# A change to a kernel

A Trainium2 kernel in raw Bass. Each change is traced through the code before it is run; then its result is given, and at the end why.

## The inputs

From the reference program:

~~~python
D_MODEL = 1024
BATCH = 1
SEQ = 128
DEPTH = 2
DEC_BATCH = 1
DEC_SEQ = 256
PAST_LEN = 128
GRID_W = 64
N_MIXERS = 2
N_SSD_LAYERS = (DEPTH + 1) // 2
N_GDN_LAYERS = DEPTH // 2
SSD_D_INNER = 2 * D_MODEL
SSD_HEADDIM = 64
SSD_HEADS = SSD_D_INNER // SSD_HEADDIM
SSD_GROUPS = 8
SSD_STATE = 128
SSD_CONV = 3
SSD_CHUNK = 128
SSD_XBC = SSD_D_INNER + 2 * SSD_GROUPS * SSD_STATE
SSD_IN = SSD_D_INNER + SSD_XBC + 2 * SSD_HEADS
GDN_K_HEADS = 8
GDN_V_HEADS = 16
GDN_HEAD_K = 128
GDN_HEAD_V = 128
GDN_QK = GDN_K_HEADS * GDN_HEAD_K
GDN_V = GDN_V_HEADS * GDN_HEAD_V
GDN_QKV = 2 * GDN_QK + GDN_V
GDN_CONV = 3
GDN_CHUNK = 64
GDN_IN = GDN_QKV + GDN_V + 4 * GDN_V_HEADS
D_FF = 2816
FFN_CONV = 3
DEEPNORM_ALPHA = (2.0 * DEPTH) ** 0.25
DEEPNORM_BETA = (8.0 * DEPTH) ** -0.25
LN_EPS = 1e-5
RMS_EPS = 1e-6
kernel_name = 'bidir_ssd_gdn_prefix_dit_step'
~~~

The reference program's inputs, by name, type and shape:

~~~text
x_prompt: float32 [1, 128, 1024]
x_sample: float32 [1, 256, 1024]
state_ssd_fwd: float32 [1, 1, 32, 64, 128]
state_ssd_bwd: float32 [1, 1, 32, 64, 128]
state_gdn_fwd: float32 [1, 1, 16, 128, 128]
state_gdn_bwd: float32 [1, 1, 16, 128, 128]
c: float32 [1, 1024]
c_ctx: float32 [1024]
w_ada: float32 [2, 1024, 6144]
b_ada: float32 [2, 6144]
ln_g: float32 [2, 2, 1024]
ln_b: float32 [2, 2, 1024]
ssd_w_in: float32 [1, 1024, 6208]
ssd_conv_w: float32 [1, 3, 4096]
ssd_conv_b: float32 [1, 4096]
ssd_dt_bias: float32 [1, 2, 32]
ssd_a_log: float32 [1, 2, 32]
ssd_d: float32 [1, 32]
ssd_norm_w: float32 [1, 2048]
ssd_w_out: float32 [1, 2048, 1024]
gdn_w_in: float32 [1, 1024, 6208]
gdn_conv_w: float32 [1, 3, 4096]
gdn_dt_bias: float32 [1, 2, 16]
gdn_a_log: float32 [1, 2, 16]
gdn_norm_w: float32 [1, 128]
gdn_w_out: float32 [1, 2048, 1024]
ffn_w_up: float32 [2, 1024, 5632]
ffn_conv_w: float32 [2, 3, 3, 2816]
ffn_conv_b: float32 [2, 2816]
ffn_w_down: float32 [2, 2816, 1024]
~~~

## The kernel

This version passes the check below. Parts that the changes do not touch are left out, as marked.

~~~python
from contextlib import ExitStack
import concourse.bass as bass
from concourse import mybir
F32 = mybir.dt.float32
F32R = mybir.dt.float32r
BF16 = mybir.dt.bfloat16
ALU = mybir.AluOpType
ACT = mybir.ActivationFunctionType
AX_X = mybir.AxisListType.X
P = 128
DEPTH = 2
D = 1024
DT = D // P
TOK = 384
# ... lines 15 to 18 left out
N_IN = 49
# ... lines 20 to 27 left out
ADA_T = 6 * DT
ALPHA = 4.0 ** 0.25
LN_EPS = 1e-5
RMS_EPS = 1e-6
SSD_H, SSD_P, SSD_G = 32, 64, 8
GDN_H, GDN_KH = 16, 8
TRI = 32
RAW = 4
ADA_1 = 2 * DT
ADA_2 = 2 * ADA_T - ADA_1
# ... lines 38 to 48 left out
class Idx:
    def __init__(self, base, i=None, step=0):
        self.base, self.i, self.step = base, i, step
    def __mul__(self, n):
        return Idx(self.base * n, self.i, self.step * n)
    def __add__(self, n):
        return Idx(self.base + n, self.i, self.step)
    @property
    def val(self):
        return self.base if self.i is None else self.i * self.step + self.base
    def mod(self, m):
        assert self.i is None or self.step % m == 0
        return self.base % m
    def div(self, m):
        assert self.i is None or self.step % m == 0
        return Idx(self.base // m, self.i, self.step // m)
def steps(eng, lo, hi, body):
    n = (hi - lo) // 4
    if n > 1:
        with eng.Fori(0, n) as i:
            for k in range(4):
                body(Idx(lo + k, i, 4))
        lo += 4 * n
    for k in range(lo, hi):
        body(Idx(k))
HEAD = 3
BACK_AT = tuple(range(11)) + (12, 14, 16, 17, 18)
# ... lines 76 to 80 left out
def trunk(nc, io):
    ctx = ExitStack()
    with ctx:
# ... lines 84 to 101 left out
        ada = put("ada", [P, 2, 48, 2], F32)
# ... lines 103 to 105 left out
        xr = put("xr", [P, DT, TOK], F32)
# ... lines 107 to 114 left out
        hhi = put("hhi", [P, DT, TOK], F32R)
# ... lines 116 to 119 left out
        head_w = tuple(put(f"head_{n}", [P, HEAD, KT_IN * P], F32R, at=free_at + a * HEAD * KT_IN * P * 4)
# ... lines 121 to 142 left out
        ps = ctx.enter_context(nc.psum_tensor("ps", [P, 8, 512], F32))
        order, raw_n, own_n, heads = [], 0, {"ada": 0, "split": 0}, 0
        taken = {}
        for name, kind, n, kt, src in (
                ("ada_first", "ada", ADA_1, KT_IN, io["w_ada"][0:ADA_1]),
                ("ssd_in", "split", N_IN, KT_IN, io["w_in"][0]),
                ("ada_rest", "ada", ADA_2, KT_IN, io["w_ada"][ADA_1:ADA_1 + ADA_2]),
                ("ssd_out", "split", N_OUT, KT_IN, io["w_out"][0]),
                ("up0", "split", 2 * FF_T, KT_IN, io["w_up"][0]), ("down0", "split", N_DOWN, KT_DOWN, io["w_down"][0]),
                ("gdn_in", "split", N_IN, KT_IN, io["w_in"][1]),
                ("gdn_out", "split", N_OUT, KT_IN, io["w_out"][1]),
                ("up1", "split", 2 * FF_T, KT_IN, io["w_up"][1]), ("down1", "split", N_DOWN, KT_DOWN, io["w_down"][1])):
            head = HEAD if name in ("up0", "gdn_in", "up1") else 0
            heads += head
            order.append(Phase(name, kind, n, kt, src, raw_n - head, own_n[kind], own_n[kind] - heads, head))
            for j in range(head, n):
                at = BACK_AT[j] if name in ("ssd_out", "down0", "gdn_out") else j
                taken[raw_n - head + at] = ("ada" if kind == "ada" else "lo", order[-1].own0 + j + 1 if kind == "ada"
                                            else order[-1].z0 + j + 1)
            if name in ("ssd_out", "down0", "gdn_out"):
                for j in range(HEAD):
                    taken[raw_n + HEAD_AT[j]] = ("head", heads + j + 1)
                raw_n += HEAD
# ... lines 166 to 169 left out
        BACKS = ("ssd_out", "down0", "gdn_out", "down1")
# ... lines 171 to 175 left out
        blk_done = sem("blk_done")
# ... lines 177 to 179 left out
        h_mod, h_hi, h_lo = sem("h_mod"), sem("h_hi"), sem("h_lo")
# ... lines 181 to 184 left out
        gate_done = sem("gate_done")
# ... lines 186 to 202 left out
        def raw_free(sp, at):
            if at >= RAW:
                kind, count = taken[at - RAW]
                sp.wait_ge({"ada": ada_used, "lo": lo_ready, "head": head_lo}[kind], count)
# ... lines 207 to 209 left out
        def load_block(sp, p, j):
            b = j + p.raw0
            if j.i is not None:
                sp.wait_ge(ada_used if p.kind == "ada" else lo_ready,
                           (j + ((p.own0 if p.kind == "ada" else p.z0) - RAW + 1)).val)
# ... lines 215 to 217 left out
        def load_first(sp, p):
            for k in range(RAW):
                load_block(sp, p, Idx(k))
        def load_rest(sp, p):
            lo = RAW + 2 * p.head
            for k in range(RAW if not p.head else p.head, lo):
                load_block(sp, p, Idx(k))
            steps(sp, lo, p.n, lambda j: load_block(sp, p, j))
        def load_back(sp, name, lo):
            p = phase[name]
            for j in range(lo, p.n):
                load_at(sp, p, j, p.raw0 + BACK_AT[j])
                if j >= 10 and j < 10 + HEAD:
                    load_at(sp, phase[NEXT[name]], j - 10, p.raw0 + HEAD_AT[j - 10])
        def split_hi(act, p, j):
            b, s, z = j + p.raw0, j + p.own0, j + p.z0
            if p.name in NEXT:
                b = Idx(p.raw0 + BACK_AT[j.base])
            early = p.head and j.i is None and j.base < p.head + SPL
            act.wait_ge(raw_in[b.mod(RAW)], ((b.div(RAW) + 1) * 16).val)
            act.wait_ge(blk_done, (s + (1 - HEAD if early else 1)).val)
            act.activation(whi[:, z.mod(SPL), 0:p.kt * P], raw[:, b.mod(RAW), 0:p.kt * P], ACT.Copy).then_inc(hi_ready, 1)
        def split_first(act, name):
            for k in range(2):
                split_hi(act, phase[name], Idx(k))
        def split_one_lo(pool, p, j):
            b, z = j + p.raw0, j + p.z0
            if p.name in NEXT:
                b = Idx(p.raw0 + BACK_AT[j.base])
# ... lines 247 to 251 left out
        def head_split_hi(act, name, k):
            at = phase[name].raw0 + HEAD_AT[k]
            act.wait_ge(raw_in[at % RAW], (at // RAW + 1) * 16)
            act.activation(head_w[0][:, k, :], raw[:, at % RAW, 0:KT_IN * P], ACT.Copy).then_inc(head_hi, 1)
        def head_split_lo(pool, name, k):
            n, at = BACKS.index(name), phase[name].raw0 + HEAD_AT[k]
            pool.wait_ge(head_hi, HEAD * n + k + 1)
            pool.tensor_tensor(head_w[1][:, k, :], raw[:, at % RAW, 0:KT_IN * P], head_w[0][:, k, :].bitcast(F32),
                               ALU.subtract).then_inc(head_lo, 1)
        def split_back_lo(pool, name, lo):
            for j in range(lo, phase[name].n):
                split_one_lo(pool, phase[name], Idx(j))
                if name in NEXT and j >= 10 and j < 10 + HEAD:
                    head_split_lo(pool, name, j - 10)
        def multiply_head(pe, n, banks):
            pe.wait_ge(head_lo, HEAD * (n + 1))
            w_hi, w_lo = head_w
            for k in range(DT):
                q = slice(k * P, (k + 1) * P)
                pe.wait_ge(h_hi, DT * (n + 1) + k + 1)
                for j, bank in enumerate(banks):
                    pe.matmul(ps[:, bank, 0:TOK], w_hi[:, j, q], hhi[:, k, :], start=(k == 0), stop=False)
                    pe.matmul(ps[:, bank, 0:TOK], w_lo[:, j, q], hhi[:, k, :], start=False, stop=False)
# ... lines 275 to 281 left out
        def staggered(eng, p, split, runs):
            for lo, hi, evacuate in runs:
# ... lines 284 to 289 left out
                for k in range(max(lo, ahead), hi):
                    evacuate(Idx(k))
        ada_flat = ada[:, :, :, :].rearrange("p l n c -> p (l n) c")
# ... lines 293 to 306 left out
        def ada_scale(dve, lay, part):
            w = ada[:, lay, part * DT:(part + 1) * DT, :]
            return dve.tensor_scalar(w, w, 1.0, None, ALU.add)
        def ada_first_pe(pe):
            pe.wait_ge(cond_silu, 1)
            for j in range(ADA_1):
                ada_block(pe, Idx(j), 5, j, ADA_1)
            pe.wait_ge(ada_row, 1)
            ada_columns(pe, ADA_1, 5)
        def ada_rows(act, bank, n):
            act.activation(arow[:, :], ps[:, bank, 0:P], ACT.Copy).then_inc(ada_row, 1)
# ... lines 318 to 325 left out
        ADA_ALL = 2 + SSD_G + 14
        SEQS = ((0, P, 0), (P, TOK, 1))
        def modulate_hi(act):
            act.wait_ge(ada_ready, 2)
            act.wait_ge(x_in, 16)
            for t in range(DT):
                for a, b, c in SEQS:
                    i = act.activation(hhi[:, t, a:b], xr[:, t, a:b], ACT.Identity, bias=ada[:, 0, t, c:c + 1],
                                       scale=ada[:, 0, DT + t, c:c + 1])
                i.then_inc(h_hi, 1)
        def modulate_lo(dve):
            dve.wait_ge(ada_ready, 2)
            dve.wait_ge(x_in, 16)
            for t in range(DT):
                for a, b, c in SEQS:
                    i = dve.tensor_scalar(hmod[:, t, a:b], xr[:, t, a:b], ada[:, 0, DT + t, c:c + 1],
                                          ada[:, 0, t, c:c + 1], ALU.mult, ALU.add)
                i.then_inc(h_mod, 1)
                dve.wait_ge(h_mod, t + 1)
                dve.wait_ge(h_hi, t + 1)
                dve.tensor_tensor(hlo[:, t, :], hmod[:, t, :], hhi[:, t, :].bitcast(F32), ALU.subtract).then_inc(h_lo, 1)
        def h_ready(pe, m, k):
            pe.wait_ge(h_hi, DT * m + k + 1)
# ... lines 349 to 360 left out
        def row(dve, ins):
            rows_done[0] += 1
            ins.then_inc(ln_row, 1)
            dve.wait_ge(ln_row, rows_done[0])
        def square(act, n, t):
# ... lines 366 to 371 left out
            act.activation(sq_new(t), xr[:, t, :], ACT.Square).then_inc(ln_sq, 1)
# ... lines 373 to 377 left out
        def run_begin(act, n, t):
# ... lines 379 to 381 left out
            act.activation(run, xr[:, t, :], ACT.Copy).then_inc(ln_acc, 1)
        def take_in(dve, n, t):
            dve.wait_ge(resid, DT * n + t + 1)
            dve.wait_ge(ln_acc, 7 * n + t)
            dve.tensor_tensor(acc if t in (3, 6) else run, run, xr[:, t, :], ALU.add).then_inc(ln_acc, 1)
        def shifted(dve, n):
            dve.wait_ge(ln_mm, 6 * n + 1)
            for t in (4, 0, 1, 2, 3, 5, 6, 7):
                x = xr[:, t, :]
# ... lines 391 to 393 left out
                else:
                    row(dve, i)
# ... lines 396 to 411 left out
        def sums_end(pe, n):
            pe.wait_ge(resid, DT * n + DT)
            column_sums(pe, ps[:, LAST_BANK, 0:3], xr[:, DT - 1, :]).then_inc(ln_mm, 1)
# ... lines 415 to 420 left out
        def sums_early(dve, n):
            dve.wait_ge(ln_mm, 6 * n + 2)
            row(dve, dve.tensor_scalar(early, ps[:, EARLY_BANK, 0:6], 1.0 / D, None, ALU.mult))
            e = eps_c if n == 0 else eps[:, 0:1].to_broadcast([P, NCH])
            row(dve, dve.tensor_tensor(early[:, 3:6], early[:, 3:6], e, ALU.add))
        def root_ready(act):
            act.activation(warm, eps[:, 0:1], ACT.Sqrt)
        def root(act, n):
            act.wait_ge(ln_stat, 3 * n + 2)
            act.activation(std_c, var_c, ACT.Sqrt).then_inc(ln_std, 1)
        def modulated(n, t):
            return ps[:, ((4, 5, 6), (5, 6, 2))[n % 2][t % 3], 0:TOK]
        def norm_dve(dve, n):
            m = n + 1
            def centred(t):
                row(dve, dve.tensor_tensor(xr[:, t, :], xr[:, t, :], delta, ALU.subtract))
# ... lines 437 to 442 stand in the diff
            dve.scalar_tensor_tensor(mean_c, ps[:, LAST_BANK, 0:3], 1.0 / D, early[:, 0:3], ALU.mult, ALU.add).then_inc(ln_stat, 1)
            dve.wait_ge(ln_stat, 3 * n + 1)
            row(dve, dve.tensor_tensor(rest_c, mean_c, mean_c, ALU.mult))
            row(dve, dve.tensor_tensor(rest_c, early[:, 3:6], rest_c, ALU.subtract))
            dve.wait_ge(ln_mm, 6 * n + 4)
            dve.scalar_tensor_tensor(var_c, ps[:, SQ_BANK, 0:3], 1.0 / D, rest_c, ALU.mult, ALU.add).then_inc(ln_stat, 1)
            dve.wait_ge(ln_std, n + 1)
            dve.reciprocal(inv_c, std_c).then_inc(ln_stat, 1)
            dve.wait_ge(ln_mm, 6 * n + 5)
            centred(0)
            dve.wait_ge(ln_mm, 6 * n + 6)
            scaled(0)
            for t in range(1, DT):
# ... lines 456 to 458 left out
                    low(t - 2)
            if m < 2 * DEPTH:
                low(DT - 2)
                low(DT - 1)
        def norm_x(act, n, t, a):
            g = v("ln_g").rearrange("p (n t) -> p n t", n=4)[:, n, :]
            b = v("ln_b").rearrange("p (n t) -> p n t", n=4)[:, n, :]
            act.activation(xr[:, t, :], xr[:, t, :], ACT.Identity, bias=b[:, a], scale=g[:, a]).then_inc(ln_x, 1)
        def norm_act(act, n):
            m = n + 1
            lay, part = m // 2, 3 * (m % 2)
            for t in range(DT):
                act.wait_ge(ln_norm, DT * n + t + 1)
# ... lines 472 to 484 stand in the diff
                norm_x(act, 3, t, slice(t, t + 1))
        l_sq, l_mm, l_std, l_inv, l_bc, l_done = (sem(x) for x in ("l_sq", "l_mm", "l_std", "l_inv", "l_bc", "l_done"))
        QK_T = 16
        def back_pe(pe, name, n, rhi, rlo, ready, hi_tile=None, lo_tile=None):
            p = phase[name]
            for j in range(p.n):
                z, t, half = p.z0 + j, j // 2, j % 2
                pe.wait_ge(lo_ready, z + 1)
                if half == 0 and t >= 2:
                    pe.wait_ge(resid, DT * n + t - 1)
                elif half == 0 and n % 2:
                    pe.wait_ge(up_out, 48 * (n // 2) + 4 + 2 * FF_T - 4 + t + 1)
                out = ps[:, t % 2, 0:TOK]
# ... lines 498 to 515 left out
        def back_act(act, name, n):
            p = phase[name]
            act.wait_ge(ada_ready, ADA_ALL)
            if n == 0:
                for b in range(2):
                    act.wait_ge(s_out[b], 16 * (SSD_G // 2))
            for j in range(p.n):
                if j + 2 < p.n:
                    split_hi(act, p, Idx(j + 2))
                if name in NEXT and 8 <= j < 8 + HEAD:
                    head_split_hi(act, name, j - 8)
                if name in NEXT and j == 14:
                    split_hi(act, phase[NEXT[name]], Idx(HEAD))
                if j == 14:
# ... lines 530 to 536 stand in the diff
                    for t in range(4):
                        square(act, n, t)
                if j >= 9 and j % 2:
                    square(act, n, j // 2)
            root(act, n)
        def back_dve(dve, n):
            p, lay, part = phase[BACKS[n]], n // 2, 2 + 3 * (n % 2)
            if n == 2:
                dve.wait_ge(x_kept, 32)
            elif n:
                dve.wait_ge(ln_x, DT * n)
            if n == 0:
# ... lines 549 to 560 stand in the diff
                                                 ALU.mult, ALU.add)
                i.then_inc(resid, 1)
            for t in range(DT):
                if t == DT - 1:
                    sums_early(dve, n)
                added(t)
                if t not in (0, 4, 7):
                    take_in(dve, n, t)
                if t == 3:
                    shifted(dve, n)
                if t == 4:
                    for q in range(1, 4):
                        add_square(dve, n, q)
                if 4 <= t < 7:
                    add_square(dve, n, t)
        def up_pe(pe, lay):
# ... lines 577 to 579 left out
            def one(j):
# ... lines 581 to 584 left out
                for k in range(DT):
                    a = whi[:, z.mod(SPL), k * P:(k + 1) * P]
                    b = wlo[:, z.mod(SPL), k * P:(k + 1) * P]
                    pe.matmul(out, a, hhi[:, k, :], start=(k == 0), stop=False)
                    pe.matmul(out, a, hlo[:, k, :], start=False, stop=False)
                    mm = pe.matmul(out, b, hhi[:, k, :], start=False, stop=(k == DT - 1))
                mm.then_inc(blk_done, 1)
            steps(pe, HEAD, 2 * FF_T, one)
        def up_act(act, lay):
# ... lines 594 to 596 left out
            def tile_centre(j):
# ... lines 598 to 600 left out
                act.activation(evac[:, t.mod(2), :], ps[:, j.mod(4), 0:TOK], ACT.Identity,
                               bias=fb[:, bass.ds(t.val, 1)], scale=fw[:, t.val, 4:5]).then_inc(f_centre, 1)
            def hidden_hi(t):
                act.wait_ge(up_out, (t * 2 + (48 * lay + 4 + 2)).val)
                act.activation(ghi[:, t.val, :], evac[:, t.mod(2) + 4, :], ACT.Copy).then_inc(g_hi, 1)
# ... lines 606 to 615 left out
            def with_x(j):
                evacuate(j)
                if j.base % 2 == 0:
                    t = j.div(2) + (-2)
                    norm_x(act, 2 * lay, t.val, bass.ds(t.val, 1))
            split_hi(act, p, Idx(HEAD + 1))
            tile_centre(Idx(0))
            silu(Idx(1))
            evacuate(Idx(2))
            staggered(act, p, lambda j: split_hi(act, p, j), [(3, 3 + 2 * DT, with_x), (3 + 2 * DT, p.n - 2, evacuate)])
            for k in range(2):
                split_hi(act, phase[f"down{lay}"], Idx(k))
                evacuate(Idx(p.n - 2 + k))
            hidden_hi(Idx(FF_T - 1))
        def up_dve(dve, lay):
# ... lines 631 to 670 left out
            all_taps(Idx(0))
            product(Idx(1))
            steps(dve, 2, 2 * FF_T, evacuate)
            hidden_lo(Idx(FF_T - 1))
        rows = put("rows", [P, 8, TOK], F32, at=proj0 + 40 * nbytes([P, TOK], F32))
        NH = (SSD_H, GDN_H)
        NB = tuple(6 * n for n in NH)
# ... lines 678 to 686 left out
        def sin_act(act):
            cw = v("conv_w").rearrange("p (l t w) -> p l t w", l=2, w=3)[:, 0]
            cb = v("conv_b").rearrange("p (l t) -> p l t", l=2)[:, 0]
            def conv_centre(t):
                act.wait_ge(blk_done, sin_block(t))
                act.wait_ge(conv_silu, t + 1)
                act.activation(evac[:, t % 2, :], ps[:, t % 4, 0:TOK], ACT.Identity, bias=cb[:, t:t + 1],
                               scale=cw[:, t, 1:2]).then_inc(centre, 1)
# ... lines 695 to 697 left out
            def gate_tile(t):
                act.wait_ge(blk_done, sin_block(t))
                act.activation(proj[:, t, :], ps[:, t % 4, 0:TOK], ACT.Silu).then_inc(gate_done, 1)
# ... lines 701 to 712 left out
            for s in range(N_IN):
                t = s - 1
                if s + 2 < N_IN:
                    split_hi(act, sin, Idx(s + 2))
# ... lines 717 to 726 left out
                if s == 11:
                    act.activation(tri_r[:, :, :], masks[:, 3:5, :], ACT.Copy)
                    act.wait_ge(dt_tok, 1)
                    act.activation(tok_hi[:, :, :], tok_s[:, 1], ACT.Copy).then_inc(tok_split, 1)
# ... lines 731 to 789 left out
        def sin_pe(pe):
            pe.sem_inc(conv_done, 4)
            def block(s, bank):
# ... lines 793 to 795 left out
                for k in range(DT):
# ... lines 797 to 800 left out
                    pe.matmul(out, a, hhi[:, k, :], start=(k == 0), stop=False)
                    pe.matmul(out, a, hlo[:, k, :], start=False, stop=False)
                    mm = pe.matmul(out, b, hhi[:, k, :], start=False, stop=(k == DT - 1))
# ... lines 804 to 821 left out
            for s in range(N_IN):
# ... lines 823 to 825 left out
                if t == CONV_T:
                    pe.wait_ge(conv_done, 33)
                    pe.sem_inc(gate_done, 4)
                if t == CONV_T + 3:
                    pe.wait_ge(conv_done, 36)
                if t >= CONV_T:
                    pe.wait_ge(gate_done, t - CONV_T + 1)
# ... lines 833 to 839 left out
        rms_sum, rms_new = (tuple(put(f"{name}{k}", [P, TOK], F32, at=scratch0 + (2 * n + k) * SPLIT // 4 + 4 * KT_IN * P)
# ... lines 841 to 848 left out
            st[0] += nbytes([P] + list(shape[1:]), dt)
            assert st[0] <= rows_at, (name, st[0], rows_at)
            return t
        xtok = tmp("xtok", [P, 2, NCH, TOK])
        s0 = tmp("s0", [P, 2, 2, 256])
        seg_hi = tmp("seg_hi", [P, 2, 2, 512], F32R)
        seg_lo = tmp("seg_lo", [P, 2, 512], F32R)
        gm_s = tmp("gm_s", [P, GM, 2, P])
        ge_s = tmp("ge_s", [P, 2, 2, 512])
        xw = tmp("xw", [P, 2, 4, 256])
        sdec = tmp("sdec", [P, 2, 256])
        s1 = tmp("s1", [P, 2, 2, 256])
        xdt = tmp("xdt", [P, 2, 2, 256])
# ... lines 862 to 868 stand in the diff
         s_fw, s_bw, s_rlo, s_add, s_skip, s_v) = (sem(x) for x in (
             "s_a s_xtok s_gm s_r s_seg s_exp s_ge s_xw s_st s_dec s_new s_stout s_xdt s_y s_eb s_ee s_in "
             "s_fw s_bw s_rlo s_add s_skip s_v").split())
        def tokens(c):
            return slice(c * P, (c + 1) * P)
        def heads(ap, n):
            return ap.unsqueeze(2).to_broadcast([P, 4, n])
        def h4(ap):
            return ap.rearrange("p (h n) -> p h n", h=4)
        def both(k, c, g, n):
            return (tok_s[:, k, c, :].rearrange("p (d h) -> p d h", d=2)[:, :, 4 * g:4 * g + 4]
                    .unsqueeze(3).to_broadcast([P, 2, 4, n]))
        def ssd_begin(eng):
# ... lines 882 to 885 left out
            eng.wait_ge(blk_done, phase["ssd_in"].own0 + N_IN + SPL)
        def ssd_sp(sp):
# ... lines 888 to 891 left out
            for g in range(SSD_G):
                b = g % 2
                if g + 1 < SSD_G:
# ... lines 895 to 898 left out
                for j in range(ADA_G[g] + RAW, min(ADA_G[g + 1] + RAW, ADA_2)):
                    load_block(sp, p, Idx(j))
            load_first(sp, phase["ssd_out"])
        def ssd_act(act):
            ssd_begin(act)
            def token_rows(u):
# ... lines 905 to 909 left out
                act.activation(xtok[:, g % 2, c, :], ps[:, 0, 0:TOK], ACT.Copy).then_inc(s_xtok, 1)
# ... lines 911 to 913 left out
            def state_out(g):
# ... lines 915 to 917 left out
                act.activation(st_sb[:, :], ps[:, 4, :], ACT.Copy).then_inc(s_stout, 1)
# ... lines 919 to 923 left out
            def gates_out(g):
# ... lines 925 to 932 left out
                for t in (2 * g, 2 * g + 1):
                    act.activation(yhi[:, t, :], gate[:, t, :], ACT.Copy, scale=nw[:, t:t + 1]).then_inc(y_hi, 1)
            def rows_lo(u):
# ... lines 936 to 938 left out
                for d in range(2):
                    for h in range(4):
                        n = 4 * g + 32 * d + h
                        i = act.activation(seg_lo[:, d, h * P:(h + 1) * P], masks[:, 1 + d, :], ACT.Copy,
                                           scale=tok_lo[:, c, n:n + 1].bitcast(F32))
# ... lines 944 to 950 left out
            for g in range(SSD_G):
                more = g + 1 < SSD_G
# ... lines 953 to 970 left out
                act.wait_ge(ada_used, ADA_1 + ADA_G[g + 1])
                act.wait_ge(ada_tr, g + 1)
                ada_rows(act, 3, ADA_G[g + 1] - ADA_G[g])
            split_first(act, "ssd_out")
            gates_out(SSD_G - 1)
        def ssd_pool(pool):
# ... lines 977 to 1023 left out
            for g in range(SSD_G):
# ... lines 1025 to 1028 left out
                if g + 1 < SSD_G:
                    decay_rows(u + 3)
                x_dt(u + 2)
                if g + 1 < SSD_G:
# ... lines 1033 to 1037 left out
            split_one_lo(pool, phase["ssd_out"], Idx(0))
            split_one_lo(pool, phase["ssd_out"], Idx(1))
            square_sums(SSD_G - 1)
        def ssd_pe(pe):
            ssd_begin(pe)
            p = phase["ada_rest"]
            def turn_rows(u):
                g, c = u // 3, u % 3
                if g == SSD_G:
# ... lines 1047 to 1101 left out
                    for d in range(2):
                        for h in (2 * q, 2 * q + 1):
                            r = 64 * (h % 2)
                            mm = pe.matmul(ps[r:r + 64, 6 + u % 2, q * P:(q + 1) * P],
                                           xdt[:, u % 2, d, h * SSD_P:(h + 1) * SSD_P],
                                           ge_s[:, u % 2, d, h * P:(h + 1) * P], tile_position=(0, r),
                                           start=(d == 0), stop=(d == 1))
                mm.then_inc(s_y, 1)
            def conditioning(g, lo, hi):
                if lo == 0:
                    pe.wait_ge(ada_ready, g + 2)
                count = ADA_G[g + 1] - ADA_G[g]
                for n in range(min(lo, count), min(hi, count)):
# ... lines 1115 to 1143 stand in the diff
                ada_columns(pe, ADA_G[g + 1] - ADA_G[g], 3)
        def ssd_dve(dve):
            dskip = v("d_skip")
            ssd_begin(dve)
            dve.wait_ge(gate_done, 20)
            n_skip = [0]
            def masked(u):
                if u >= 3 * SSD_G:
                    return
                dve.wait_ge(s_xtok, u + 1)
                dve.tensor_tensor(gm_s[:, u % GM], ps[:, 0, 3 * P:4 * P].unsqueeze(1).to_broadcast([P, 2, P]),
                                  masks[:, 1:3, :], ALU.mult).then_inc(s_gm, 1)
            def decayed(u):
# ... lines 1157 to 1204 left out
            for g in range(SSD_G):
# ... lines 1206 to 1217 left out
                if g + 1 < SSD_G:
# ... lines 1219 to 1222 left out
                ada_bias(dve, 3, ADA_1 + ADA_G[g], ADA_G[g + 1] - ADA_G[g]).then_inc(ada_ready, 1)
            dve.wait_ge(ada_ready, 2 + SSD_G)
            gates_lo(SSD_G - 1)
            count = [2 + SSD_G]
# ... lines 1227 to 1231 left out
            for m in range(1, 2 * DEPTH):
                lay, part = m // 2, 3 * (m % 2)
                g, b = (v(x).rearrange("p (n t) -> p n t", n=4)[:, m - 1, :].unsqueeze(2).to_broadcast([P, DT, 2])
                        for x in ("ln_g", "ln_b"))
                shift_w, scale_w = (ada[:, lay, q * DT:(q + 1) * DT, :] for q in (part, part + 1))
# ... lines 1237 to 1240 left out
            for x in ("ln_g", "ln_b"):
                then(dve.tensor_scalar(v(x)[:, 0:3 * DT], v(x)[:, 0:3 * DT], ALPHA, None, ALU.mult))
        def y_lo_tile(t):
            return t // 2 + 8 * (t % 2)
        def rms_root(act):
            act.wait_ge(rms_mm, 1)
            act.activation(ps[:, 7, 0:TOK], ps[:, 7, 0:TOK], ACT.Sqrt, scale=1.0 / 2048, bias=eps[:, 1:2]).then_inc(rms_std, 1)
        def rms_total(pe):
            pe.wait_ge(s_v, 3 * SSD_G)
            pe.wait_ge(rms_add, 2 * SSD_G - 2)
# ... lines 1251 to 1261 left out
        def mixer_hi(act, i):
            for t in range(4 * i, 4 * i + 4):
                act.activation(yhi[:, y_hi_tile(t), :], gate[:, t, :], ACT.Copy).then_inc(y_hi, 1)
# ... lines 1265 to 1302 left out
        kkb = tuple(put(f"kkb{k}", [P, 2, 512], F32, at=a) for k, a in enumerate((so_at, S1_at, raw_at + 18432)))
# ... lines 1304 to 1354 left out
        def gdn_sp(sp):
            sp.wait_ge(blk_done, phase["gdn_in"].own0 + N_IN + SPL)
            for i in range(HG):
# ... lines 1358 to 1361 left out
                if i == HG - 1:
# ... lines 1363 to 1365 left out
                    sp.dma_start(xr[:, :, :], io["x_keep"]).then_inc(x_kept, 16)
# ... lines 1367 to 1411 left out
        def gdn_pe(pe):
# ... lines 1413 to 1421 left out
            def level_64_second(i):
                pe.wait_ge(g_td, i + 1)
                for d in range(2):
                    pe.wait_ge(g_n5d, 2 * i + d + 1)
                    pe.wait_ge(g_n5a, 2 * i + d + 1)
                    for m in range(12 * d, 12 * d + 12):
                        n = slice((m - 12 * d) * TRI, (m - 12 * d + 1) * TRI)
# ... lines 1429 to 1515 left out
            pe.wait_ge(gate_done, 40)
# ... lines 1517 to 1609 left out
        def key_query(act, i, c):
# ... lines 1611 to 1614 left out
            elif i and c == LAT2:
                if i > 1:
                    act.wait_ge(g_sq, 3 * i - 3)
            elif i:
                act.wait_ge(g_qk, 3 * i)
            act.activation(kq_of(i, c).rearrange("p k t n -> p (k t n)"), ps[:, KQ_BANK, :], ACT.Copy).then_inc(g_kqs, 1)
        def decay_exp(act, i, c):
# ... lines 1622 to 1624 left out
            elif i > 1 and c == LAT2:
                act.wait_ge(g_yt, 3 * i - 3)
            elif i and c == CTX:
                act.wait_ge(g_n, 3 * i)
            act.activation(ge_of(i, c), ps[:, SEG_BANK[c], :], ACT.Exp).then_inc(g_e, 1)
        def diagonals(act, i, c):
# ... lines 1631 to 1633 left out
            for b in range(4):
                q = slice(32 * b, 32 * b + 32)
                a = act.activation(
                    Dg[q, :, 0:NM].rearrange("p n (d m) -> p d m n", d=2)[:, :, 4 * c:4 * c + 4, :],
                    N[q, :, q].rearrange("p (d m) n -> p d m n", d=2)[:, :, 4 * c:4 * c + 4, :], ACT.Copy)
            a.then_inc(g_dg, 1)
        def last_diagonals(dve, i):
# ... lines 1641 to 1644 left out
            for b in range(4):
                q = slice(32 * b, 32 * b + 32)
# ... lines 1647 to 1649 left out
        def keep_values(act, i, c, bank):
            if c == CTX:
                act.wait_ge(g_vt, 3 * i + 3)
            act.activation(vtok(i)[:, c, :], ps[:, bank, :], ACT.Copy).then_inc(g_vtok, 1)
        def keep_keys(act, i):
            act.wait_ge(g_kt, 3 * i + 3)
            act.activation(ktok(i)[:, 0:2, :], ps[:, 3, :].rearrange("p (c n) -> p c n", c=2), ACT.Copy)
            act.activation(ktok(i)[:, 2, :], ps[:, 0 if i else 4, 0:256], ACT.Copy).then_inc(g_ktok, 1)
# ... lines 1658 to 1660 left out
        def gdn_act(act):
            for i in range(HG):
                more, far = i + 1 < HG, i + 2 < HG
                for d in range(2):
                    act.wait_ge(g_w5, 2 * i + d + 1)
                    act.activation(W5[64:96, 12 * d:12 * d + 12, :], packed(ps[64:96, 2 + d, 0:384], TRI), ACT.Copy,
                                   scale=-1.0).then_inc(g_n5a, 1)
# ... lines 1668 to 1673 left out
                act.activation(F[0:32, 0:12, 32:64], packed(ps[0:32, 0, 0:384], TRI), ACT.Copy).then_inc(g_o5a, 1)
                act.wait_ge(g_o5, 2 * i + 2)
                act.activation(X64[64:96, :, 32:64], packed(ps[64:96, 3, 0:384], TRI), ACT.Copy).then_inc(g_o5a, 1)
                act.activation(F[32:64, 12:24, 0:32], packed(ps[32:64, 1, 0:384], TRI), ACT.Copy).then_inc(g_o5a, 1)
# ... lines 1678 to 1683 left out
                for b in range(2):
                    q = slice(32 * b, 32 * b + 32)
                    act.activation(X64[q, :, q], Td[q, 0:12, :], ACT.Copy)
                act.wait_ge(g_w6, 3 * i + 2)
                act.activation(W6[0:64, 8:16, :], packed(ps[0:64, 1, :], 64), ACT.Copy, scale=-1.0).then_inc(g_n6a, 1)
                for b in range(4):
                    q = slice(32 * b, 32 * b + 32)
                    a = act.activation(F[q, 12:24, q], Td[q, 12:24, :], ACT.Copy)
# ... lines 1692 to 1702 left out
                act.activation(F[64:128, 12:20, 0:64], packed(ps[64:128, 3, :], 64), ACT.Copy)
                act.activation(F[64:128, 20:24, 0:64], packed(ps[64:128, 0, 0:256], 64), ACT.Copy).then_inc(g_fa, 1)
                def values(q):
                    act.wait_ge(g_tr, 6 * i + q + 1)
                    act.activation(vn[:, TASK_SLOT[q], :], ps[:, TASK_BANK[q], :], ACT.Copy).then_inc(g_vna, 1)
                def negated(q):
                    act.wait_ge(g_wt, 4 * i + q - 1)
                    act.activation(wk[:, q - 2, :], ps[:, ROW_BANK[q - 2], :], ACT.Copy, scale=-1.0).then_inc(g_wta, 1)
                def squared(c):
                    act.wait_ge(g_om, 3 * i + c + 1)
                    for h in range(4):
                        a = act.activation(sqo[:, h * P:(h + 1) * P], ps[:, OUT_BANK[c], h * P:(h + 1) * P], ACT.Square,
                                           scale=P ** -0.5, accum_out=ss[:, c, 0, h:h + 1])
                    a.then_inc(g_sq, 1)
                    act.wait_ge(g_sq, 3 * i + c + 1)
                    act.activation(ss[:, c, 1, :], ss[:, c, 0, :], ACT.Identity, bias=eps[:, 1:2]).then_inc(g_ss, 1)
# ... lines 1719 to 1733 left out
                for q in range(2):
                    act.wait_ge(g_st, 4 * i + q + 3)
                    act.activation(so[:, q, :], ps[:, ADD_BANK[q], :], ACT.Copy).then_inc(g_so, 1)
# ... lines 1737 to 1760 left out
        def decay_rows(pool, i, c):
            if c == LAT2:
                pool.wait_ge(g_seg, 3 * i + 1)
            elif i:
# ... lines 1765 to 1794 left out
        def gdn_pool(pool):
# ... lines 1796 to 1836 left out
            pool.wait_ge(blk_done, phase["gdn_in"].own0 + N_IN + SPL)
# ... lines 1838 to 1906 left out
        def gdn_dve(dve):
            nw = v("gdn_norm")
            def diagonal_rows(i):
                dve.wait_ge(g_ud, i + 1)
                for b in (2, 3):
                    q = slice(32 * b, 32 * b + 32)
                    dve.tensor_copy(F[q, 0:12, q], Ud[q, 0:12, :])
                    dve.tensor_copy(X64[q, :, 32 * b - 64:32 * b - 32], Ud[q, 12:24, :])
                for b in (0, 1):
                    q = slice(32 * b, 32 * b + 32)
# ... lines 1917 to 1939 left out
            lo, hi = slice(0, 64), slice(64, 128)
# ... lines 1941 to 1965 left out
            dve.wait_ge(blk_done, gin.own0 + N_IN + SPL)
# ... lines 1967 to 2025 left out
        gin = phase["gdn_in"]
        def gin_block(t):
            return gin.own0 + SPL + t + 2
        def l2_row(t):
            return t if t < 8 else 64 + t - 8
        def gin_sp(sp):
            for s in range(HEAD, 14):
                load_block(sp, gin, Idx(s))
            sp.wait_ge(ln_x, 2 * DT)
            sp.dma_start(io["x_keep"], xr[:, :, :]).then_inc(x_kept, 16)
            for s in range(14, N_IN):
                load_block(sp, gin, Idx(s))
        def gin_pool(pool):
            for s in range(HEAD, N_IN):
                b, n = gin.raw0 + s, gin.z0 + s
                pool.wait_ge(hi_ready, n + 1)
                pool.tensor_tensor(wlo[:, n % SPL, 0:D], raw[:, b % RAW, 0:D], whi[:, n % SPL, 0:D].bitcast(F32),
                                   ALU.subtract).then_inc(lo_ready, 1)
                if s in (15, 16):
                    decay_rows(pool, 0, s - 15)
                if s == 28:
                    decay_rows(pool, 0, 2)
                if s == 25:
                    pool.wait_ge(l_mm, 2 + QK_T)
                    pool.memset(Dg[:, :, NM:TRI], 0.0).then_inc(g_pad, 1)
                if s == 30:
                    weighted_products(pool, 0, 0)
                if s == 32:
# ... lines 2054 to 2060 stand in the diff
                    decay_rows(pool, 1, 1)
        def gin_act(act):
            cw = v("conv_w").rearrange("p (l t w) -> p l t w", l=2, w=3)[:, 1]
            cb = v("conv_b").rearrange("p (l t) -> p l t", l=2)[:, 1]
            def conv_centre(t):
                act.wait_ge(blk_done, gin_block(t))
                act.wait_ge(conv_silu, CONV_1 + t + 1)
                act.activation(evac[:, t % 2, :], ps[:, t % 4, 0:TOK], ACT.Identity, bias=cb[:, t:t + 1],
                               scale=cw[:, t, 1:2]).then_inc(centre, 1)
            def silu(t):
                act.wait_ge(conv_done, DONE_1 + 4 + t + 1)
                act.activation(proj[:, t, :], evac[:, t % 2, :], ACT.Silu).then_inc(conv_silu, 1)
            def gate_tile(t):
                act.wait_ge(blk_done, gin_block(t))
                act.activation(proj[:, t, :], ps[:, t % 3, 0:TOK], ACT.Silu).then_inc(gate_done, 1)
# ... lines 2076 to 2079 left out
            def l2_root():
                act.wait_ge(l_mm, 2 + QK_T)
                act.activation(inv[0:64, :], ps[0:64, 4, 0:TOK], ACT.Sqrt, scale=float(P), bias=eps[0:64, 2:3])
                act.activation(inv[64:P, :], ps[64:P, 4, 0:TOK], ACT.Sqrt, bias=eps[64:P, 1:2]).then_inc(l_std, 1)
            def rates():
                act.wait_ge(dt_abs, 2)
                act.activation(rows1[0:64, 2, :], rows1[0:64, 1, :], ACT.Exp)
                act.activation(ea[0:64, :], v("a_log")[0:64, 1:2], ACT.Exp)
                act.activation(rows1[32:64, 6, :], rows1[32:64, 0, :], ACT.Exp, scale=-1.0).then_inc(dt_exp, 1)
            def rate_logs():
                act.wait_ge(dt_one, 2)
                act.activation(rows1[0:64, 4, :], rows1[0:64, 3, :], ACT.Ln).then_inc(dt_ln, 1)
            def sums_exp():
                act.wait_ge(dt_cum, 2)
                for c in range(NCH):
                    i = act.activation(dec_g[:, c, :], ps[:, 6 + c // 2, (c % 2) * NB[1]:(c % 2 + 1) * NB[1]], ACT.Exp)
                i.then_inc(dt_dec, 1)
            for s in range(N_IN):
# ... lines 2098 to 2113 stand in the diff
                    rates()
                if s == 2:
                    rate_logs()
                if s == 13:
                    sums_exp()
                if s == 21:
                    l2_root()
                if s == 22:
                    act.activation(identr[:, :], ident, ACT.Copy)
                    act.wait_ge(l_inv, 1)
                    act.activation(inv_hi[:, :], inv, ACT.Copy).then_inc(l_std, 1)
                if s == 26:
                    decay_exp(act, 0, 0)
                if s in (28, 30):
                    key_query(act, 0, (s - 28) // 2)
                if s == 32:
                    decay_exp(act, 0, 1)
                    key_query(act, 0, 2)
                    diagonals(act, 0, 0)
                if s == 33:
                    decay_exp(act, 0, 2)
                if s == 35:
                    diagonals(act, 0, 1)
                if s == 40:
                    keep_values(act, 0, 0, 4)
                    keep_values(act, 0, 1, 5)
# ... lines 2140 to 2146 stand in the diff
            r = [rows1[0:64, k, :] for k in range(8)]
            n = [DT_CH]
            def linked(ins):
                n[0] += 1
                ins.then_inc(dt_ch, 1)
                dve.wait_ge(dt_ch, n[0])
            def conv_taps(t):
                dve.wait_ge(centre, CONV_1 + t + 1)
                a, o = evac[:, t % 2, :], ps[:, t % 4, 0:TOK]
                for x, y in ((0, P), (P, TOK)):
                    i = dve.scalar_tensor_tensor(a[:, x + 1:y], o[:, x:y - 1], cw[:, t, 0:1], a[:, x + 1:y],
                                                 ALU.mult, ALU.add)
                i.then_inc(left, 1)
# ... lines 2160 to 2168 left out
            for s in range(N_IN):
# ... lines 2170 to 2225 left out
        def gin_pe(pe):
            pe.sem_inc(l_mm, 2)
            pe.sem_inc(conv_done, 4)
            def block(s, bank):
                n = gin.z0 + s
                pe.wait_ge(lo_ready, n + 1)
                out = ps[:, bank, 0:TOK]
                for k in range(DT):
                    a = whi[:, n % SPL, k * P:(k + 1) * P]
                    b = wlo[:, n % SPL, k * P:(k + 1) * P]
                    pe.matmul(out, a, hhi[:, k, :], start=(k == 0), stop=False)
                    pe.matmul(out, a, hlo[:, k, :], start=False, stop=False)
                    mm = pe.matmul(out, b, hhi[:, k, :], start=False, stop=(k == DT - 1))
# ... lines 2239 to 2264 left out
            for s in range(N_IN):
# ... lines 2266 to 2268 left out
                if t == CONV_T:
                    pe.wait_ge(conv_done, 2 * DONE_1 - 1)
                    pe.sem_inc(gate_done, 4)
                if t >= CONV_T:
                    pe.wait_ge(gate_done, 20 + t - CONV_T + 2)
                if s == 0:
                    multiply_head(pe, 1, (4, 0, 1))
                if s >= HEAD:
# ... lines 2277 to 2282 left out
                if s == 9:
                    rate_rows()
                if s == 11:
                    rate_sums()
                if s == 23:
                    pe.wait_ge(l_std, 2)
                    pe.wait_ge(l_inv, 2)
                    pe.wait_ge(dt_dec, 2)
                if 23 <= s < 31:
                    l2_spread(2 * (s - 23))
                    l2_spread(2 * (s - 23) + 1)
                if s == 24:
                    segments(pe, 0, 0)
# ... lines 2296 to 2301 stand in the diff
                if s == 31:
                    pe.wait_ge(l_done, 2 + QK_T)
                if s in (31, 32):
                    segments(pe, 0, s - 30)
                if s == 31:
                    products(pe, 0, 2)
                if s == 33:
                    turned(pe, 0, 1)
                if s == 34:
                    turned(pe, 0, 2)
                if s == 38:
                    pe.wait_ge(conv_done, 2 * DONE_1)
                    value_rows(pe, 0, 0, 4)
                    value_rows(pe, 0, 1, 5)
                    value_rows(pe, 0, 2, 3)
                if s == 41:
                    pe.wait_ge(g_vtok, 3)
# ... lines 2319 to 2328 stand in the diff
                    pe.wait_ge(g_td, 1)
                    entry_decay(pe, 0, LAT1, 0, 6)
                    entry_decay(pe, 0, LAT1, 1, 7)
        block = ctx.enter_context(nc.Block())
        @block.sync
        def _(sp):
            sp.dma_start(vec[:], io["vec"]).then_inc(consts_in, 16)
            load_first(sp, phase["ada_first"])
            sp.dma_start(masks[:], io["masks"]).then_inc(masks_in, 16)
            load_rest(sp, phase["ada_first"])
            sp.dma_start(xr[:], io["x"]).then_inc(x_in, 16)
            load_first(sp, phase["ssd_in"])
            sp.dma_start(tri32[:], io["negtri"]).then_inc(tri_in, 16)
            load_rest(sp, phase["ssd_in"])
# ... lines 2343 to 2352 left out
            for t in range(0, DT, 2):
                sp.wait_ge(ln_x, 3 * DT + t + 2)
                sp.dma_start(io["y"][:, t:t + 2, :], xr[:, t:t + 2, :]).then_inc(out_done, 16)
            sp.wait_ge(out_done, 8 * DT)
            for b in range(2):
                sp.wait_ge(s_out[b], 16 * (SSD_G // 2))
        @block.gpsimd
        def _(pool):
            for lay in range(DEPTH):
# ... lines 2362 to 2368 left out
                split_lo(pool, phase[f"up{lay}"], HEAD)
                split_back_lo(pool, f"down{lay}", 0)
        @block.scalar
        def _(act):
# ... lines 2373 to 2379 left out
            for lay in range(DEPTH):
                if lay == 0:
# ... lines 2382 to 2384 left out
                    act.activation(negtri[:], tri32[:], ACT.Copy).then_inc(tri_ready, 1)
# ... lines 2386 to 2442 left out
def layouts(q):
# ... lines 2444 to 2481 left out
    col, row = np.arange(TRI)[:, None], np.arange(TRI)[None, :]
    negtri = np.tile(-(row > col).astype(np.float32).reshape(1, TRI * TRI), (P, 1))
    x = np.concatenate([f["x_prompt"][0], f["x_sample"][0]], 0)
    sin, gin = f["ssd_w_in"][0], f["gdn_w_in"][0]
# ... lines 2486 to 2491 left out
    s_ssd = s_ssd.reshape(2, SSD_G, 256, P).transpose(1, 3, 0, 2)
    s_gdn = np.stack([f["state_gdn_fwd"][0, 0], f["state_gdn_bwd"][0, 0]])
    s_gdn = s_gdn.reshape(2, 4, 4, P, P).transpose(1, 3, 0, 2, 4)
    out = {
# ... lines 2496 to 2498 left out
        "w_in0": np.roll(blocks(sin, KT_IN, 1), 1, 0), "w_in1": np.roll(blocks(gin, KT_IN, 1), 1, 0),
# ... lines 2500 to 2504 left out
def kernel(**inputs):
# ... lines 2506 to 2515 left out
    for name, shape in (("y", (P, DT, TOK)), ("o_ssd", (SSD_G, P, 2, 256)), ("o_gdn", (4, P, 2, 512))):
# ... lines 2517 to 2524 left out
    return tuple(np.ascontiguousarray(a) for a in got)
~~~

## The check

Each version is built for the chip and then run in the instruction-level simulator with its race detector on. The run must end, and the outputs must be finite and agree with the reference within bounds. A version can fail by a data race, a semaphore race, a deadlock, NaN or inf, wrong values, a read of memory that it has not written, or a refusal by the build. The simulator fills memory that was never written with NaN and refuses most reads of bytes that still belong to an earlier tile.

## Change 1, to the kernel above

~~~diff
--- before.py
+++ after.py
@@ -437,6 +437,7 @@
             def scaled(t):
                 dve.tensor_tensor(xr[:, t, :], xr[:, t, :], inv_std, ALU.mult).then_inc(ln_norm, 1)
             def low(t):
+                dve.wait_ge(h_mod, DT * m + t + 1)
                 dve.wait_ge(h_hi, DT * m + t + 1)
                 dve.tensor_tensor(hlo[:, t, :], modulated(n, t), hhi[:, t, :].bitcast(F32), ALU.subtract).then_inc(h_lo, 1)
             dve.wait_ge(ln_mm, 6 * n + 3)
@@ -472,13 +473,20 @@
                 if t >= 3:
                     act.wait_ge(h_lo, DT * m + t - 2)
                 h = modulated(n, t)
+                if t == 0:
+                    for a, b, c in SEQS:
+                        i = act.activation(hhi[:, t, a:b], xr[:, t, a:b], ACT.Identity,
+                                           bias=ada[:, lay, part * DT + t, c:c + 1],
+                                           scale=ada[:, lay, (part + 1) * DT + t, c:c + 1])
+                    i.then_inc(h_hi, 1)
                 for a, b, c in SEQS:
                     i = act.activation(h[:, a:b], xr[:, t, a:b], ACT.Identity,
                                        bias=ada[:, lay, part * DT + t, c:c + 1],
                                        scale=ada[:, lay, (part + 1) * DT + t, c:c + 1])
                 i.then_inc(h_mod, 1)
-                act.wait_ge(h_mod, DT * m + t + 1)
-                act.activation(hhi[:, t, :], h, ACT.Copy).then_inc(h_hi, 1)
+                if t:
+                    act.wait_ge(h_mod, DT * m + t + 1)
+                    act.activation(hhi[:, t, :], h, ACT.Copy).then_inc(h_hi, 1)
         def norm_last(act):
             for t in range(DT):
                 act.wait_ge(ln_norm, DT * 3 + t + 1)
@@ -530,7 +538,7 @@
                     root_ready(act)
                 if n == 0 and j == 1:
                     rms_root(act)
-                if j == 1:
+                if j == 2:
                     run_begin(act, n, 0)
                 if j == 9:
                     run_begin(act, n, 4)
@@ -549,12 +557,13 @@
                 dve.wait_ge(rms_mm, 2)
                 row(dve, dve.tensor_scalar(eps_c, ps[:, SHIFT_BANK, 0:NCH], LN_EPS / 2048, LN_EPS * RMS_EPS, ALU.mult, ALU.add))
                 dve.wait_ge(rms_std, 1)
-                for t in range(DT):
-                    row(dve, dve.scalar_tensor_tensor(xr[:, t, :], ps[:, 7, 0:TOK], ALPHA, xr[:, t, :], ALU.mult, ALU.mult))
                 for b in range(2):
                     dve.wait_ge(s_out[b], 16 * (SSD_G // 2))
             def added(t):
                 x, o = xr[:, t, :], ps[:, t % 2, 0:TOK]
+                if n == 0 and t < 4:
+                    for q in (t,) if t < 3 else range(3, DT):
+                        row(dve, dve.scalar_tensor_tensor(xr[:, q, :], ps[:, 7, 0:TOK], ALPHA, xr[:, q, :], ALU.mult, ALU.mult))
                 dve.wait_ge(blk_done, p.own0 + SPL + 2 * t + 2)
                 for a, b, c in SEQS:
                     i = dve.scalar_tensor_tensor(x[:, a:b], o[:, a:b], ada[:, lay, part * DT + t, c:c + 1], x[:, a:b],
@@ -862,7 +871,7 @@
         e_in = tmp("e_in", [P, 2, 2, 256])
         y_in = tmp("y_in", [P, 2, 256])
         st_sb = tmp("st_sb", [P, 512])
-        ADA_G = tuple(10 * g for g in range(SSD_G)) + (ADA_2,)
+        ADA_G = (0, 14, 24, 34, 44, 53, 62, 71, ADA_2)
         s_s0 = [sem(f"s_s0{k}") for k in range(2)]
         s_out = [sem(f"s_out{k}") for k in range(2)]
         (s_a, s_xtok, s_gm, s_r, s_seg, s_exp, s_ge, s_xw, s_st, s_dec, s_new, s_stout, s_xdt, s_y, s_eb, s_ee, s_in,
@@ -1115,29 +1124,41 @@
                     ada_block(pe, Idx(p.raw0 + ADA_G[g] + n), 3, n, count)
             for c in range(NCH):
                 turn_rows(c)
+                conditioning(0, 2 * c, 2 * c + 2)
             segment(0)
+            conditioning(0, 6, 8)
             for g in range(SSD_G):
                 u = 3 * g
                 segment(u + 1)
                 last = g + 1 == SSD_G
                 states(g)
-                conditioning(g, 0, 2)
+                if g:
+                    conditioning(g, 0, 2)
                 entry_decays(g, 0)
                 outputs(u)
-                conditioning(g, 2, 5 if last else 4)
+                if g:
+                    conditioning(g, 2, 5 if last else 4)
+                else:
+                    conditioning(g, 8, 10)
                 turn_rows(u + 3)
                 segment(u + 2)
                 entry_decays(g, 1)
-                conditioning(g, 5 if last else 4, 8 if last else 6)
+                if g:
+                    conditioning(g, 5 if last else 4, 8 if last else 6)
+                else:
+                    conditioning(g, 10, 12)
                 entry(g, 0)
                 turn_rows(u + 4)
-                conditioning(g, 8 if last else 6, 10 if last else 8)
+                if g:
+                    conditioning(g, 8 if last else 6, 10 if last else 8)
                 outputs(u + 1)
                 turn_rows(u + 5)
                 if g + 1 < SSD_G:
                     segment(u + 3)
                 entry(g, 1)
-                if g + 1 < SSD_G:
+                if g == 0:
+                    conditioning(g, 12, 14)
+                elif g + 1 < SSD_G:
                     conditioning(g, 8, 10)
                 outputs(u + 2)
                 pe.wait_ge(ada_row, g + 2)
@@ -2054,7 +2075,7 @@
                     weighted_products(pool, 0, 1)
                 if s == 35:
                     weighted_products(pool, 0, 2)
-                if s == 46:
+                if s == 44:
                     decay_rows(pool, 1, 0)
                 if s == 47:
                     pool.wait_ge(lo_ready, n)
@@ -2098,16 +2119,18 @@
                 t = s - 1
                 if s == 0:
                     split_hi(act, gin, Idx(HEAD + 1))
-                if HEAD + 2 <= s + 2 < N_IN:
+                if HEAD + 3 <= s + 2 < N_IN:
                     split_hi(act, gin, Idx(s + 2))
                 if 0 <= t < CONV_T:
                     conv_centre(t)
+                if s == 2:
+                    split_hi(act, gin, Idx(HEAD + 2))
                 if 1 <= t <= CONV_T:
                     silu(t - 1)
                 if t >= CONV_T:
                     gate_tile(t)
-                if 1 <= s <= DT:
-                    norm_x(act, 1, s - 1, slice(s - 1, s))
+                if 3 <= s < 3 + DT:
+                    norm_x(act, 1, s - 3, slice(s - 3, s - 2))
                 if 3 <= s < 3 + QK_T:
                     l2_square(s - 3)
                 if s == 1:
@@ -2140,7 +2163,7 @@
                     keep_values(act, 0, 2, 3)
                 if s == 43:
                     keep_keys(act, 0)
-                if s == 48:
+                if s == 47:
                     decay_exp(act, 1, 0)
         def gin_dve(dve):
             cw = v("conv_w").rearrange("p (l t w) -> p l t w", l=2, w=3)[:, 1]
@@ -2296,6 +2319,7 @@
                 if s == 27:
                     pe.wait_ge(l_done, 2 + 4)
                     products(pe, 0, 0)
+                if s == 28:
                     turned(pe, 0, 0)
                 if s == 29:
                     products(pe, 0, 1)
@@ -2319,10 +2343,10 @@
                     key_rows(pe, 0, 0, 3, 0)
                     key_rows(pe, 0, 1, 3, 256)
                     key_rows(pe, 0, 2, 4, 0)
-                if s == 46:
+                if s == 45:
                     pe.wait_ge(g_ktok, 1)
                     products(pe, 1, 0)
-                if s == 47:
+                if s == 46:
                     segments(pe, 1, 0)
                 if s == 48:
                     turned(pe, 1, 0)
~~~

### Trace

**Step 1, the hunks in order.**
- `low(t)`: DVE gains a wait on `h_mod`.
- `norm_act`: for t = 0 `hhi` is written from `xr` and bumps `h_hi` before the PSUM tile `h` is written. The copy from `h` stays for t ≥ 1.
- `back_act`: `run_begin(act, n, 0)` moves from j = 1 to j = 2.
- `back_dve`: the eight rms scalings of `xr` (reading PSUM bank 7) move into `added`: q = 0, 1, 2, then 3..7 at t = 3.
- `ADA_G`: ten blocks per group become 14, 10, 10, 10, 9, 9, 9, 9.
- `ssd_pe`: group 0's conditioning starts among the first `turn_rows` (bank 3, raw slots, `ada_used`).
- `gin_pool`: `decay_rows(pool, 1, 0)` moves from 46 to 44.
- `gin_act`: the split of block 5 moves to s = 2, `norm_x` to s = 3..10, and `decay_exp(1, 0)` to 47.
- `gin_pe`: `turned(0, 0)` moves to 28, `products(1, 0)` to 45 and `segments(1, 0)` to 46.

**Step 2, `h_hi` before `h_mod`.** Could `low(0)` read bank `modulated(n, 0)` too early? For m = 2, t = 0, `h_hi` reaches 17 before `h` is written. The added wait `h_mod >= 17` holds DVE until the write is complete. The order of the two tiles on the ACT queue does not matter, since the last write of each tile carries its own increment. For t ≥ 1 ACT waits `h_mod` itself before the copy, so the extra DVE wait is only redundant. In m = 0 DVE raises `h_mod` to 8; ACT adds eight per norm after that, so DT*m + t + 1 fits.

**Step 3, PE starting sooner.** `multiply_head` waits `h_hi >= DT*(n+1)+1` and then writes its banks. In gin these are 4, 0, 1, while `modulated(1, t)` uses 5, 6, 2, so bank 5 may be written while PE fills 4. For the up phases `modulated` uses 4, 5, 6. The banks of their head multiply are left out; the later up evacuations read `j.mod(4)`, that is 0..3. The operands of the new activation match `modulate_hi`: SBUF input, `[P,1]` bias and scale, F32R output. The value rounded is the same affine result, so numbers do not change.

**Step 4, modulated slots.** For t = 3 `h` reuses the bank of t = 0; ACT waits `h_lo >= DT*m + 1`, which `low(0)` gives after both its waits. No cycle: `h_mod` for t = 0 needs only `ln_norm`.

**Step 5, the residual scaling.** Does anyone read `xr` tile q unscaled? Tile 0 is scaled with `row(...)`, which waits for completion, before `added(0)` uses it. Tiles 1 and 2 follow the same way. At t = 3 tiles 3..7 are all scaled. `shifted` then touches 4, 0, 1, 2, 3, 5, 6, 7, after `take_in(3)`, so every tile is scaled. `take_in` waits `resid`. `rows_done[0]` counts in trace order, so the `ln_row` values stay consistent inside DVE.

**Step 6, bank 7 held longer.** DVE now reads bank 7 until `added(3)`. Printed PE writes in `back_pe` go to banks 0 and 1. `shifted` waits `ln_mm 6n+1`, and its position after `take_in(3)` suggests a sum over `acc`, which follows the last bank 7 read. The PE lines 498 to 515 are left out, so an earlier writer of bank 7 cannot be excluded or shown.

**Step 7, `run_begin` at j = 2.** DVE at `take_in(1)` waits `ln_acc >= 7n+1`. ACT at j = 2 first does `split_hi(4)`, which waits block 4 − SPL. Blocks 0 to 3 need no `resid` of this phase (`t >= 2` starts at block 4), so ACT gets there and no cycle forms.

**Step 8, coverage of `ADA_G`.** Group 0: 0-2, 2-4, 4-6, 6-8, 8-10, 10-12, 12-14, that is 14. Groups 1 to 3: ten in pairs; groups 4 to 6: nine through `min`. Group 7: 0-2, 2-5, 5-8, 8-10 cut to 9. The sum is 80 = ADA_2. A count of 14 lies below the 16 that `ada_first_pe` runs. `ada_rows` waits `ADA_1 + ADA_G[g+1]`, 30 for g = 0, and PE reaches 30 before its `ada_row` wait.

**Step 9, raw blocks for the early conditioning.** Blocks 4..7 are now read before `states(0)`. SP loads 4..17 in iteration g = 0, after lines 895 to 898. If these held a wait on group 0's final state, PE and SP would block each other. Those lines are left out. The printed part shows only `b = g % 2` and `if g + 1 < SSD_G:`. The slot waits themselves close: block 4 needs block 0 used, which PE does after `turn_rows(0)`. Group 1's first load, block 18, comes after group 0's.

**Step 10, bank 3 at the hand-over.** Gate tile t = 47 is read by ACT from bank 3 (47 % 4). `conditioning(0, 0, 2)` writes bank 3 after `turn_rows(0)` only. A collision needs PE to pass without `gate_done` 20. `ssd_begin` shows only the `blk_done` wait; its other lines and the start of `turn_rows` are left out. `turn_rows(0)` itself overwrites bank 0, last read by gate tile 44, so some gate wait must precede it, but its value is not visible. This stays an open risk.

**Step 11, gin splits.** ACT order of splits is 4, 5, 6, so `hi_ready` stays in step with Pool. Block 5 at s = 2 waits at most for block 3, whose bank is covered by `sem_inc(conv_done, 4)`. Its raw load precedes SP's `ln_x` wait. No block is skipped: s = 4 gives 6 and s = 46 gives 48.

**Step 12, `norm_x` later.** Tiles 0..7 go at s = 3..10. SP waits `ln_x >= 16` after loading block 13. ACT at s = 10 splits block 12, already requested; at s = 12 it needs 14, loaded after the wait. No cycle.

**Step 13, the gin tail.** PE at 45 waits `g_ktok`. ACT gives it at s = 43 after `gate_tile(42)` and `split_hi(45)`; both need only blocks PE issues before that wait. `segments(1, 0)` at 46 follows Pool's rows at 44. `decay_exp(1, 0)` at ACT 47 needs PE 46, which does not need ACT 47.

**Step 14, weighing.** No printed line yields a failure. The riskiest new access is the t = 0 read of the modulated bank, closed by `dve.wait_ge(h_mod, DT * m + t + 1)`. Doubts remain on unseen lines, among them an earlier writer of bank 7 in step 6, a hang through SP in step 9 and a bank 3 overlap in step 10. The counts fit closely throughout, so the forecast is a pass with moderate confidence.

Verdict before the run: it passes the check (chance of passing: 66 in 100).

### Result

The version failed with a data race.

~~~text
PsumBankConflict: PSUM bank conflict (core 0): PE WRITE(ps) and the earlier Activation READ(ps) both use PSUM bank 3, partitions 0-31, and nothing orders them: the earlier instruction is Activation instruction #156 and engine PE is only synchronized with Activation instructions through #153.
Prior Instruction I-2092 : ACT Activation wait:S[blk_done]>=51 out=[dt.float32@proj_67_set+18048:[[18432, 128], [1, 384]]] in=[dt.float32@ps_set+1536:[[4096, 128], [1, 384]], 0, 1, 0] func=ActivationFunctionType.Silu  update:S[gate_done]++1
Current Instruction I-5994 :  PE Matmult wait:S[raw_in1]>=272 out=[dt.float32@ps_set+1536:[[4096, 32], [1, 128]]] in=[dt.float32@raw_53_set+1408:[[5632, 128], [1, 128]], dt.float32@scond_55_set+30:[[496, 128], [1, 32]]] start_tensor_calc=True stop_tensor_calc=False tile_size=(128, 32) tile_position=(0, 0) 
~~~

## Trying a fix

Step 10 found it: Activation's Silu at `blk_done` 51, reading `ps_set+1536`, is gate tile 47 in bank 3; PE's write is `conditioning(0, 0, 2)`. PE knows ACT through #153, not #156. The early call needs `gate_done` 20.

~~~diff
--- before.py
+++ after.py
@@ -1125,4 +1125,6 @@
             for c in range(NCH):
                 turn_rows(c)
+                if c == 0:
+                    pe.wait_ge(gate_done, 20)
                 conditioning(0, 2 * c, 2 * c + 2)
             segment(0)
~~~

Four increments by PE plus sixteen gate tiles make 20, so the wait covers tile 47 before bank 3 is written. ACT needs only blocks that PE has already issued, so this wait adds no cycle. The early call stays in place. A hang through SP's left-out lines, an early write to bank 7 or an unordered access among the moved gin calls could still appear, having been hidden by this stop. Chance of passing: 77 in 100.

The patched version passed the check.

The pass confirms that ordering gate tile 47 before the first `conditioning(0, 0, 2)` write removes the reported race, and that SP's left-out lines cause no hang here; it was not run on a chip. The patch cures the fault. PE now holds that first block until all sixteen gate tiles are read. Later calls need no `gate_done` wait of their own. The moved gin calls were not tested alone.

## Why change 1 failed

The deciding rule, from the message and the Trainium skill's PSUM page, is that two engines' accesses to one bank and quadrant must be ordered. `blk_done` proves that matmuls ended, not that ACT has read them. Before the change, three `turn_rows`, two segments and `states(0)` came first, and their waits likely implied the read. By that page an overlap on a chip raises `PSUM_COLLISION` with mostly wrong reads.

The trace in hindsight. Step 10 named the exact pair, then ended with "This stays an open risk", and step 14 forecast a pass. The trace never computed PE's last printed gate wait, which at t = 47 is `gate_done` >= 16: four plus twelve tiles, up to tile 43. It also missed that `ssd_dve` follows `ssd_begin(dve)` with its own `dve.wait_ge(gate_done, 20)`, a strong sign that the shared prologue does not give that order.

Step 10's inference that "some gate wait must precede" the overwrite of bank 0 is also unsound. PE can learn of tile 44 through a later ACT split that reaches it by `hi_ready` and `lo_ready`; #153 may be such a split, which is likely but not shown. That order says nothing about tile 47. Step 14 then ranked the `h_mod` access as riskiest, although an explicit wait closes it and nothing printed closes bank 3. The SP hang doubted in step 9 did not occur in the patched version, which keeps the same `ADA_G`.

To carry over. When PE writes are moved ahead to the start of a phase, list the last access by another engine, read or write, to each bank and quadrant in the phase before, and find the wait, or the chain of waits, that covers it. A count of finished matmuls such as `blk_done` does not order the evacuation.
